# Rounding and splitting of the last attention output weight tile moved from the held step into the final step of the sliding-window layer

A Trainium2 kernel in raw Bass, reviewed for correctness before it was run.

## The reference

~~~python
import math
import jax, jax.numpy as jnp
from jax import lax
import numpy as np
D_MODEL = 1024
BATCH = 1
SEQ = 512
DEPTH = 2
N_A_LAYERS = DEPTH // 2
N_B_LAYERS = DEPTH - N_A_LAYERS
EPS = 1e-6
A_HEADS = 8
A_DK = 128
A_DV = 256
A_QK_W = A_HEADS * A_DK
A_V_W = A_HEADS * A_DV
A_CONV_CH = 2 * A_QK_W + A_V_W
A_IN_W = A_CONV_CH + A_V_W + 2 * A_HEADS
CONV_W = 4
CHUNK = 64
B_Q_HEADS = 32
B_KV_HEADS = 4
B_GROUP = B_Q_HEADS // B_KV_HEADS
B_HD = 64
B_W = B_Q_HEADS * B_HD
B_KV_W = B_KV_HEADS * B_HD
WINDOW = 128
BLOCK = 128
N_BUCKETS = 32
MAX_DIST = 128
def rms_norm(x, g):
    xf = x.astype(jnp.float32)
    y = xf * lax.rsqrt(jnp.mean(xf * xf, axis=-1, keepdims=True) + EPS)
    return (y * g.astype(jnp.float32)).astype(x.dtype)
def l2_norm(x):
    xf = x.astype(jnp.float32)
    return xf * lax.rsqrt(jnp.sum(xf * xf, axis=-1, keepdims=True) + EPS)
def causal_depthwise_conv(x, w):
    c = x.shape[-1]
    return lax.conv_general_dilated(
        x, w[:, None, :].astype(x.dtype), window_strides=(1,),
        padding=[(CONV_W - 1, 0)], dimension_numbers=("NWC", "WIO", "NWC"),
        feature_group_count=c)
def chunk_gated_delta_rule(q, k, v, g, beta):
    B, T, H, _ = q.shape
    N = T // CHUNK
    def chunks(t):
        return t.reshape(B, N, CHUNK, H, -1).transpose(0, 1, 3, 2, 4)
    q, k, v = chunks(q), chunks(k), chunks(v)
    g = jnp.cumsum(g.reshape(B, N, CHUNK, H).transpose(0, 1, 3, 2), axis=-1)
    beta = beta.reshape(B, N, CHUNK, H).transpose(0, 1, 3, 2)
    tri = jnp.tril(jnp.ones((CHUNK, CHUNK), dtype=bool))
    strict = jnp.tril(jnp.ones((CHUNK, CHUNK), dtype=bool), -1)
    decay = jnp.exp(jnp.where(tri, g[..., :, None] - g[..., None, :], -jnp.inf))
    kk = jnp.einsum("bnhcd,bnhsd->bnhcs", k, k)
    lower = jnp.where(strict, beta[..., :, None] * kk * decay, 0.0)
    rhs = jnp.concatenate([v * beta[..., None], k * (beta * jnp.exp(g))[..., None]], axis=-1)
    sol = lax.linalg.triangular_solve(lower, rhs, left_side=True, lower=True, unit_diagonal=True)
    u, w = sol[..., :A_DV], sol[..., A_DV:]
    qk = jnp.einsum("bnhcd,bnhsd->bnhcs", q, k) * decay
    q_dec = q * jnp.exp(g)[..., None]
    k_dec = k * jnp.exp(g[..., -1:] - g)[..., None]
    g_last = jnp.exp(g[..., -1])
    def step(S, inp):
        qk_i, qd_i, kd_i, u_i, w_i, gl_i = inp
        v_new = u_i - jnp.einsum("bhck,bhkv->bhcv", w_i, S)
        o = jnp.einsum("bhck,bhkv->bhcv", qd_i, S) + jnp.einsum("bhcs,bhsv->bhcv", qk_i, v_new)
        S = S * gl_i[..., None, None] + jnp.einsum("bhck,bhcv->bhkv", kd_i, v_new)
        return S, o
    xs = tuple(t.swapaxes(0, 1) for t in (qk, q_dec, k_dec, u, w, g_last))
    S0 = jnp.zeros((B, H, A_DK, A_DV), jnp.float32)
    _, o = lax.scan(step, S0, xs)
    return o.transpose(1, 0, 3, 2, 4).reshape(B, T, H, A_DV)
def gated_deltanet_mixer(h, w_in, conv_w, a_log, dt_bias, o_gain, w_out):
    B, T, _ = h.shape
    proj = h @ w_in
    qkv, z, ab = jnp.split(proj, [A_CONV_CH, A_CONV_CH + A_V_W], axis=-1)
    qkv = jax.nn.silu(causal_depthwise_conv(qkv, conv_w))
    q, k, v = jnp.split(qkv, [A_QK_W, 2 * A_QK_W], axis=-1)
    q = l2_norm(q.reshape(B, T, A_HEADS, A_DK)) * (A_DK ** -0.5)
    k = l2_norm(k.reshape(B, T, A_HEADS, A_DK))
    v = v.reshape(B, T, A_HEADS, A_DV).astype(jnp.float32)
    b_logit, a_logit = jnp.split(ab.astype(jnp.float32), 2, axis=-1)
    beta = jax.nn.sigmoid(b_logit)
    g = -jnp.exp(a_log.astype(jnp.float32)) * jax.nn.softplus(a_logit + dt_bias.astype(jnp.float32))
    o = chunk_gated_delta_rule(q, k, v, g, beta)
    o = rms_norm(o, o_gain) * jax.nn.silu(z.reshape(B, T, A_HEADS, A_DV).astype(jnp.float32))
    return o.reshape(B, T, A_V_W).astype(h.dtype) @ w_out
def shared_kv(x, kv_norm, w_kv, k_gain):
    B, T, _ = x.shape
    nb = T // BLOCK
    kv = rms_norm(x, kv_norm) @ w_kv
    k, v = jnp.split(kv, 2, axis=-1)
    k = rms_norm(k.reshape(B, T, B_KV_HEADS, B_HD), k_gain)
    v = v.reshape(B, T, B_KV_HEADS, B_HD)
    def band(t):
        tb = t.reshape(B, nb, BLOCK, B_KV_HEADS, B_HD)
        prev = jnp.concatenate([jnp.zeros_like(tb[:, :1]), tb[:, :-1]], axis=1)
        return jnp.concatenate([prev, tb], axis=2)
    return band(k), band(v)
def t5_causal_bucket(dist):
    n = np.maximum(dist, 0)
    max_exact = N_BUCKETS // 2
    large = max_exact + (np.log(np.maximum(n, 1) / max_exact) / np.log(MAX_DIST / max_exact)
                         * (N_BUCKETS - max_exact)).astype(np.int64)
    large = np.minimum(large, N_BUCKETS - 1)
    return np.where(n < max_exact, n, large).astype(np.int32)
def band_bias_and_mask(rel_bias, seq):
    nb = seq // BLOCK
    qi = np.arange(BLOCK)[:, None]
    s = np.arange(2 * BLOCK)[None, :]
    dist = qi + BLOCK - s
    in_window = (dist >= 0) & (dist < WINDOW)
    bias = rel_bias.astype(jnp.float32)[jnp.asarray(t5_causal_bucket(dist))]
    bias = bias.transpose(2, 0, 1).reshape(B_KV_HEADS, B_GROUP, BLOCK, 2 * BLOCK)
    key_pos = np.arange(nb)[:, None] * BLOCK - BLOCK + s
    mask = in_window[None] & (key_pos >= 0)[:, None, :]
    return bias, jnp.asarray(mask)
def swa_sink_mixer(h, w_in, q_gain, sinks, w_out, k_band, v_band, bias, mask):
    B, T, _ = h.shape
    nb = T // BLOCK
    q, z = jnp.split(h @ w_in, 2, axis=-1)
    q = rms_norm(q.reshape(B, T, B_Q_HEADS, B_HD), q_gain) * (B_HD ** -0.5)
    q = q.reshape(B, nb, BLOCK, B_KV_HEADS, B_GROUP, B_HD)
    logits = jnp.einsum("bnqkgd,bnskd->bnkgqs", q, k_band).astype(jnp.float32) + bias
    logits = jnp.where(mask[None, :, None, None], logits, -jnp.inf)
    sink = sinks.astype(jnp.float32).reshape(B_KV_HEADS, B_GROUP)[..., None, None]
    m = jnp.maximum(jnp.max(logits, axis=-1, keepdims=True), sink)
    p = jnp.exp(logits - m)
    probs = p / (jnp.sum(p, axis=-1, keepdims=True) + jnp.exp(sink - m))
    o = jnp.einsum("bnkgqs,bnskd->bnqkgd", probs.astype(v_band.dtype), v_band)
    o = o.reshape(B, T, B_W) * jax.nn.silu(z)
    return o @ w_out
def first_inputs(seed: int = 0) -> dict:
    key = jax.random.key(seed)
    ks = jax.random.split(key, 20)
    f = jnp.float32
    D = D_MODEL
    nA, nB = N_A_LAYERS, N_B_LAYERS
    def nrm(k, shape, scale):
        return jax.random.normal(k, shape, f) * scale
    dt = jnp.exp(jax.random.uniform(ks[5], (nA, A_HEADS), f, math.log(1e-3), math.log(1e-1)))
    return {
        "x": nrm(ks[0], (BATCH, SEQ, D), 1.0),
        "a_norm": 1.0 + nrm(ks[1], (nA, D), 0.02),
        "a_w_in": nrm(ks[2], (nA, D, A_IN_W), D ** -0.5),
        "a_conv": nrm(ks[3], (nA, CONV_W, A_CONV_CH), CONV_W ** -0.5),
        "a_A_log": jnp.log(jax.random.uniform(ks[4], (nA, A_HEADS), f, 1.0, 16.0)),
        "a_dt_bias": dt + jnp.log(-jnp.expm1(-dt)),
        "a_o_gain": 1.0 + nrm(ks[6], (nA, A_DV), 0.02),
        "a_w_out": nrm(ks[7], (nA, A_V_W, D), A_V_W ** -0.5),
        "kv_norm": 1.0 + nrm(ks[8], (D,), 0.02),
        "w_kv": nrm(ks[9], (D, 2 * B_KV_W), D ** -0.5),
        "k_gain": 1.0 + nrm(ks[10], (B_HD,), 0.02),
        "rel_bias": nrm(ks[11], (N_BUCKETS, B_Q_HEADS), 0.5),
        "b_norm": 1.0 + nrm(ks[12], (nB, D), 0.02),
        "b_w_in": nrm(ks[13], (nB, D, 2 * B_W), D ** -0.5),
        "b_q_gain": 1.0 + nrm(ks[14], (nB, B_HD), 0.02),
        "b_sinks": nrm(ks[15], (nB, B_Q_HEADS), 0.5),
        "b_w_out": nrm(ks[16], (nB, B_W, D), B_W ** -0.5),
    }
def first_block(x, a_norm, a_w_in, a_conv, a_A_log, a_dt_bias, a_o_gain, a_w_out,
              kv_norm, w_kv, k_gain, rel_bias,
              b_norm, b_w_in, b_q_gain, b_sinks, b_w_out):
    bias, mask = band_bias_and_mask(rel_bias, x.shape[1])
    k_band = v_band = None
    for layer in range(DEPTH):
        if layer < N_A_LAYERS:
            i = layer
            x = x + gated_deltanet_mixer(rms_norm(x, a_norm[i]), a_w_in[i], a_conv[i], a_A_log[i],
                                         a_dt_bias[i], a_o_gain[i], a_w_out[i])
            if layer == N_A_LAYERS - 1:
                k_band, v_band = shared_kv(x, kv_norm, w_kv, k_gain)
        else:
            j = layer - N_A_LAYERS
            x = x + swa_sink_mixer(rms_norm(x, b_norm[j]), b_w_in[j], b_q_gain[j], b_sinks[j],
                                   b_w_out[j], k_band, v_band, bias, mask)
    return x
N_MIXERS = 2
POOL_WINDOWS = (2, 4, 8, 16)
N_POOL_GROUPS = len(POOL_WINDOWS)
POOL_GROUP_DIM = D_MODEL // N_POOL_GROUPS
CONV_KERNEL = 31
D_FF = ((8 * D_MODEL // 3 + 255) // 256) * 256
RMS_EPS = 1e-6
LN_EPS = 1e-5
FFN_RESIDUAL_WEIGHT = 0.5
N_POOL_LAYERS = len(range(0, DEPTH, N_MIXERS))
N_CONV_LAYERS = len(range(1, DEPTH, N_MIXERS))
def rmsnorm(x, g):
    xf = x.astype(jnp.float32)
    y = xf * lax.rsqrt(jnp.mean(xf * xf, axis=-1, keepdims=True) + RMS_EPS)
    return (y * g.astype(jnp.float32)).astype(x.dtype)
def layernorm(x, g, b):
    xf = x.astype(jnp.float32)
    mu = jnp.mean(xf, axis=-1, keepdims=True)
    xc = xf - mu
    var = jnp.mean(xc * xc, axis=-1, keepdims=True)
    y = xc * lax.rsqrt(var + LN_EPS) * g.astype(jnp.float32) + b.astype(jnp.float32)
    return y.astype(x.dtype)
def swiglu_ffn(x, w_in, w_out):
    gate, up = jnp.split(x @ w_in, 2, axis=-1)
    return (jax.nn.silu(gate) * up) @ w_out
def pool_mixer(x, w_pool, b_pool, scale):
    B, S, D = x.shape
    xf = x.astype(jnp.float32)
    c = jnp.concatenate([jnp.zeros((B, 1, D), jnp.float32), jnp.cumsum(xf, axis=1)], axis=1)
    t = jnp.arange(S)
    parts = []
    for g, w in enumerate(POOL_WINDOWS):
        cg = c[..., g * POOL_GROUP_DIM:(g + 1) * POOL_GROUP_DIM]
        lo = jnp.clip(t - w // 2, 0, S)
        hi = jnp.clip(t - w // 2 + w, 0, S)
        cnt = (hi - lo).astype(jnp.float32)
        win_sum = jnp.take(cg, hi, axis=1) - jnp.take(cg, lo, axis=1)
        parts.append(win_sum / cnt[None, :, None])
    pooled = jnp.concatenate(parts, axis=-1) - xf
    pooled = pooled.astype(x.dtype).reshape(B, S, N_POOL_GROUPS, POOL_GROUP_DIM)
    y = jnp.einsum('bsgc,gcd->bsgd', pooled, w_pool).reshape(B, S, D) + b_pool
    return y * scale
def conformer_conv(x, w_pw1, b_pw1, w_dw, b_dw, ln_g, ln_b, w_pw2, b_pw2):
    D = x.shape[-1]
    a, gate = jnp.split(x @ w_pw1 + b_pw1, 2, axis=-1)
    h = a * jax.nn.sigmoid(gate)
    h = lax.conv_general_dilated(
        h, w_dw[:, None, :], window_strides=(1,),
        padding=[(CONV_KERNEL // 2, CONV_KERNEL // 2)],
        dimension_numbers=('NWC', 'WIO', 'NWC'),
        feature_group_count=D) + b_dw
    h = jax.nn.silu(layernorm(h, ln_g, ln_b))
    return h @ w_pw2 + b_pw2
def second_inputs(seed: int = 0) -> dict:
    key = jax.random.key(seed)
    ks = jax.random.split(key, 16)
    D, F, K = D_MODEL, D_FF, CONV_KERNEL
    nrm = lambda k, shape, s: jax.random.normal(k, shape, jnp.float32) * s
    return {
        "x": nrm(ks[0], (BATCH, SEQ, D), 1.0),
        "norm_g": 1.0 + nrm(ks[1], (DEPTH, 3, D), 0.05),
        "ffn_w_in": nrm(ks[2], (DEPTH, 2, D, 2 * F), D ** -0.5),
        "ffn_w_out": nrm(ks[3], (DEPTH, 2, F, D), F ** -0.5),
        "pool_w": nrm(ks[4], (N_POOL_LAYERS, N_POOL_GROUPS, POOL_GROUP_DIM, POOL_GROUP_DIM), POOL_GROUP_DIM ** -0.5),
        "pool_b": nrm(ks[5], (N_POOL_LAYERS, D), 0.02),
        "pool_scale": 1.0 + nrm(ks[6], (N_POOL_LAYERS, D), 0.1),
        "conv_w_pw1": nrm(ks[7], (N_CONV_LAYERS, D, 2 * D), D ** -0.5),
        "conv_b_pw1": nrm(ks[8], (N_CONV_LAYERS, 2 * D), 0.02),
        "conv_w_dw": nrm(ks[9], (N_CONV_LAYERS, K, D), K ** -0.5),
        "conv_b_dw": nrm(ks[10], (N_CONV_LAYERS, D), 0.02),
        "conv_ln_g": 1.0 + nrm(ks[11], (N_CONV_LAYERS, D), 0.05),
        "conv_ln_b": nrm(ks[12], (N_CONV_LAYERS, D), 0.02),
        "conv_w_pw2": nrm(ks[13], (N_CONV_LAYERS, D, D), D ** -0.5),
        "conv_b_pw2": nrm(ks[14], (N_CONV_LAYERS, D), 0.02),
        "final_g": 1.0 + nrm(ks[15], (D,), 0.05),
    }
def second_block(x, norm_g, ffn_w_in, ffn_w_out, pool_w, pool_b, pool_scale,
              conv_w_pw1, conv_b_pw1, conv_w_dw, conv_b_dw, conv_ln_g, conv_ln_b,
              conv_w_pw2, conv_b_pw2, final_g):
    for i in range(DEPTH):
        x = x + FFN_RESIDUAL_WEIGHT * swiglu_ffn(rmsnorm(x, norm_g[i, 0]), ffn_w_in[i, 0], ffn_w_out[i, 0])
        h = rmsnorm(x, norm_g[i, 1])
        j = i // N_MIXERS
        if i % N_MIXERS == 0:
            x = x + pool_mixer(h, pool_w[j], pool_b[j], pool_scale[j])
        else:
            x = x + conformer_conv(h, conv_w_pw1[j], conv_b_pw1[j], conv_w_dw[j], conv_b_dw[j],
                                   conv_ln_g[j], conv_ln_b[j], conv_w_pw2[j], conv_b_pw2[j])
        x = x + FFN_RESIDUAL_WEIGHT * swiglu_ffn(rmsnorm(x, norm_g[i, 2]), ffn_w_in[i, 1], ffn_w_out[i, 1])
    return rmsnorm(x, final_g)
def setup_inputs(seed=0):
    out = dict(first_inputs(seed))
    for name, value in second_inputs(seed + 1).items():
        if name != "x":
            out[name + "_2"] = value
    return out
def reference(
    x, a_norm, a_w_in, a_conv, a_A_log, a_dt_bias, a_o_gain, a_w_out, kv_norm, w_kv, k_gain,
    rel_bias, b_norm, b_w_in, b_q_gain, b_sinks, b_w_out, norm_g_2, ffn_w_in_2, ffn_w_out_2,
    pool_w_2, pool_b_2, pool_scale_2, conv_w_pw1_2, conv_b_pw1_2, conv_w_dw_2, conv_b_dw_2,
    conv_ln_g_2, conv_ln_b_2, conv_w_pw2_2, conv_b_pw2_2, final_g_2,
):
    x = first_block(
        x, a_norm, a_w_in, a_conv, a_A_log, a_dt_bias, a_o_gain, a_w_out, kv_norm, w_kv, k_gain,
        rel_bias, b_norm, b_w_in, b_q_gain, b_sinks, b_w_out,
    )
    return second_block(
        x, norm_g_2, ffn_w_in_2, ffn_w_out_2, pool_w_2, pool_b_2, pool_scale_2, conv_w_pw1_2,
        conv_b_pw1_2, conv_w_dw_2, conv_b_dw_2, conv_ln_g_2, conv_ln_b_2, conv_w_pw2_2,
        conv_b_pw2_2, final_g_2,
    )
_drawn_inputs = setup_inputs
def setup_inputs(seed=0):
    import zlib
    import numpy as np
    out = dict(_drawn_inputs(seed))
    spreads = {}
    factors = {'a_norm': 2.756,
     'a_o_gain': 4.891,
     'kv_norm': 8.0,
     'k_gain': 8.0,
     'b_norm': 8.0,
     'b_q_gain': 8.0,
     'b_sinks': 64.0,
     'pool_b_2': 200.0,
     'conv_b_pw1_2': 200.0,
     'conv_b_dw_2': 200.0,
     'conv_ln_b_2': 200.0,
     'conv_b_pw2_2': 200.0,
     'norm_g_2': 8.0,
     'ffn_w_in_2': 4.272,
     'ffn_w_out_2': 4.262,
     'pool_w_2': 2.956,
     'pool_scale_2': 32.184,
     'conv_w_pw1_2': 35.339,
     'conv_w_dw_2': 35.662,
     'conv_ln_g_2': 64.0,
     'conv_w_pw2_2': 26.998}
    for name, (base, spread) in spreads.items():
        noise = np.random.default_rng([zlib.crc32(name.encode()), seed]).standard_normal(out[name].shape)
        drawn = base * np.exp(spread * noise) if base else spread * noise
        out[name] = __import__('jax').numpy.asarray(drawn.astype(out[name].dtype))
    for name, factor in factors.items():
        out[name] = (out[name] * factor).astype(out[name].dtype)
    return out
~~~

## The kernel before

This version passed the check below.

Parts that the change does not touch are left out, as marked.

~~~python
import math
from contextlib import ExitStack
import numpy as np
import concourse.bass as bass
from concourse import mybir
F32 = mybir.dt.float32
F32R = mybir.dt.float32r
ACT = mybir.ActivationFunctionType
ALU = mybir.AluOpType
P = 128
D = 1024
T = 512
KC = D // P
TC = T // P
A_HEADS, A_DK, A_DV, TAPS = 8, 128, 256, 4
A_QK_W, A_V_W = A_HEADS * A_DK, A_HEADS * A_DV
A_Z0 = 2 * A_QK_W + A_V_W
A_AB0 = A_Z0 + A_V_W
A_PAIRS = A_HEADS // 2
B_HEADS, B_KV, B_HD = 32, 4, 64
B_W, B_KV_W = B_HEADS * B_HD, B_KV * B_HD
WINDOW = 128
BUCKETS, MAX_DIST = 32, 128
FF = 2816
FF_STEPS = FF // 256
HT = T // 2
PLAIN = 2
DW = 31
DW_PAD = DW // 2
SHIFTS = 4
PE_STEPS = 5
PE_TAPS = SHIFTS * PE_STEPS
POOL_PAD = 8
LEVELS = 5
BK = 32
TILE = 2048
MASKED = -1e30
EPS, LN_EPS = 1e-6, 1e-5
A_BODY = "IIIIIIOO"
A_TILES = "IIII" + A_BODY * (A_PAIRS - 2) + "IIIIII" + "IIFFOO"
B_STEPS = B_HEADS // 4
B_TILES = "II" + "IIO" * (B_STEPS - 2) + "IIF" + "O"
FF_PAIRS = (FF_STEPS - 1) // 2
FF_ORDER = [("g", 0), ("u", 0), ("g", 1), ("u", 1), ("o", 0), ("g", 2), ("u", 2), ("o", 1), ("o", 2)]
for _s in range(3, FF_STEPS, 2):
    FF_ORDER += [("g", _s), ("u", _s), ("g", _s + 1), ("u", _s + 1), ("o", _s), ("o", _s + 1)]
FF_TILES = "".join("O" if u == "o" else "I" for u, _ in FF_ORDER)
TILES = A_TILES + "II" + B_TILES
T_KV = len(A_TILES)
T_B = T_KV + 2
T_FF = [len(TILES)]
TILES += FF_TILES
T_POOL = len(TILES)
TILES += "P"
T_FF.append(len(TILES))
TILES += FF_TILES
T_FF.append(len(TILES))
TILES += FF_TILES
T_PW1 = len(TILES)
TILES += "I" * 8
T_PW2 = len(TILES)
TILES += "O" * 4
T_FF.append(len(TILES))
TILES += FF_TILES
CHUNKS = {"I": 2, "O": 8, "F": 8, "P": 8}
def weight_slots():
    slots, last = [], 1
    for t in range(len(TILES)):
        first = next((x for x in T_FF if x <= t < x + len(FF_ORDER)), None)
        if first is None:
            slots.append(1 - last)
# ... lines 72 to 81 left out
SLOTS = weight_slots()
def weight_slot(t):
    return SLOTS[t]
CHUNK_CREDIT, SPLIT_CREDIT, IN_CREDIT, OUT_CREDIT = 1, 2, 4, 8
# ... lines 86 to 119 left out
DW_ROWS = DW * KC
PARAMS = {}
# ... lines 122 to 135 left out
def build(nc, x, a_norm, a_w_in, a_conv, a_A_log, a_dt_bias, a_o_gain, a_w_out, kv_norm, w_kv,
# ... lines 137 to 140 left out
    with ctx:
        def sb(name, shape, dt=F32, into=ctx):
            return into.enter_context(nc.sbuf_tensor(name, shape, dt))
        def sem(name):
            return ctx.enter_context(nc.semaphore(name))
# ... lines 146 to 174 left out
        NORM_COLS = 7 * T
        B_COLS = 15688
# ... lines 177 to 268 left out
        rel_scratch = nc.dram_tensor("rel_scratch", [B_HEADS, 3 * P], F32, kind="Internal").ap()
        rel_band = bass.AP(tensor=rel_scratch.tensor, offset=0, ap=[[3 * P, B_HEADS], [1, P], [1, 2 * P]])
        band_scratch = nc.dram_tensor("band_scratch", [P, 4 * TC * (P + 2 * POOL_PAD)], F32, kind="Internal").ap()
        gate_scratch = nc.dram_tensor("gate_scratch", [2, A_HEADS, T], F32, kind="Internal").ap()
        gate_rows = [bass.AP(tensor=gate_scratch.tensor, offset=u * A_HEADS * T, ap=[[T, A_HEADS], [0, P], [1, T]])
                     for u in range(2)]
        ps = ctx.enter_context(nc.psum_tensor("ps", [P, 8, T], F32))
# ... lines 276 to 296 left out
        SMALL = 16 * 5
        LN_STAT = 7
        POOL_STAT = 3
        COPIED = (1, 2, 4, 5, 6, 8)
        ROOTED = [m for m in range(10) if m != LN_STAT]
        SCALED = (0, 2)
        LAST_STAT = 9
        SQUARES_LEFT = {POOL_STAT: (6, 7), 4: (6, 7), LAST_STAT: (7,)}
        TOTALED = [m for m in range(1, 10) if m != LN_STAT and m not in SQUARES_LEFT]
        SPREAD = (0,)
# ... lines 307 to 317 left out
        def load(sp, t, src, i=None, period=0, freed=False):
# ... lines 319 to 322 left out
            sp.dma_start(dst, src).then_inc(raw_loaded[t % 2], 16)
        def round_tile(act, t, i=None, period=0):
            act.wait_ge(raw_loaded[t % 2], at(lambda u: 16 * (u // 2 + 1), t, i, period))
            if t >= 2 or i is not None:
# ... lines 327 to 496 left out
        def act_gained(act, m, q, t, gain, last=None, before_last=None):
            for n in range(KC):
# ... lines 499 to 502 left out
                if n == KC - 1 and last is not None and m != POOL_STAT:
                    round_tile(act, last)
                if n >= 2:
                    act.wait_ge(sum_ready, 7 * m + n - 1)
# ... lines 507 to 530 left out
        NA = len(A_BODY)
        heads = (0, 1)
        lv = range(1, LEVELS)
        ROWS = [slice(BK * n, BK * n + BK) for n in range(4)]
# ... lines 535 to 564 left out
        QKV = range(8)
# ... lines 566 to 863 left out
        def act_a_first(act):
            n_act.begin(act, n_act.n)
            round_tile(act, 1)
            for c in (0, 1):
                act_take_q(act, c, -1)
            round_tile(act, 2)
            act_gates(act)
            for c in (2, 3):
                act_take_q(act, c, -1)
            round_tile(act, 3)
            for c in (0, 1):
                act_silu(act, c, -1)
            for c in (4, 5):
                act_take_q(act, c, -1)
            act_decays(act)
            round_tile(act, 4)
            for c in (2, 3):
                act_silu(act, c, -1)
            for c in (6, 7):
                act_take_q(act, c, -1)
        def act_a(act, i):
# ... lines 885 to 893 left out
            def rounded(k):
                if last:
                    k = {1: None, 2: 2, 3: 3, 4: None, 5: 4, 6: 5, 7: None}[k]
                    if k is not None:
                        round_tile(act, T_KV - 6 + k)
                elif held and k >= 6:
                    if k == 6:
                        round_tile(act, *a_tile_at(0, i + 1))
                else:
                    round_tile(act, *a_tile_at(k, i))
            if last:
                act.wait_ge(pair_ready, pairs_before(T_KV - 4) + 1)
# ... lines 906 to 996 left out
            if last:
                round_tile(act, T_KV)
            else:
                round_tile(act, *a_tile_at(1 if held else 0, i + 1))
        def dve_pair(dve, t, src, i=None, period=0):
            buf = pairs_before(t) % 2
# ... lines 1003 to 1217 left out
        NB = 2 * len("IIO")
# ... lines 1219 to 1284 left out
        def act_kv(act):
            fn = nc.scalar.activation
            round_tile(act, T_B)
            for c in range(2):
                act.wait_ge(in_free, in_before(T_KV) + c + 1 + IN_CREDIT)
# ... lines 1290 to 1293 left out
            act_h(act, 2, after={4: key_root})
            round_tile(act, T_B + 1)
            q_act.begin(act, 8)
            b_act.begin(act, 2)
# ... lines 1298 to 1300 left out
            act_q_hi(act, -1, 1)
            round_tile(act, T_B + 2)
            kv_pe.wait(act, "vt")
            kv_act.done("vt", fn(v_tok[:].rearrange("p q c -> p (q c)"),
# ... lines 1305 to 1358 left out
        def b_out_tile(j, pp):
            return (T_B + 4 + 3 * pp, j) if pp == 0 or not last_step(j, pp) else (T_FF[0] - 1, None)
        def last_step(j, pp):
            return isinstance(j, int) and 2 * j + pp == B_STEPS - 1
        def held_step(j, pp):
            return isinstance(j, int) and 2 * j + pp == B_STEPS - 2
        T_HELD = T_FF[0] - 2
# ... lines 1366 to 1368 left out
                q_dve.wait(pe, f"lo{c}{pp}", j)
                nc.tensor.matmul(ps[:, bank + c], head_ones[:], q_hi[:, pp, c], start=True, stop=False)
                q_pe.done(f"ss{c}{pp}", nc.tensor.matmul(ps[:, bank + c], head_ones[:], q_lo[:, c], start=False, stop=True))
        def pe_b(pe, j, pp):
            mm, tr = nc.tensor.matmul, nc.tensor.transpose
            m = lambda name, ins: b_pe.done(f"{name}{pp}", ins)
            last = last_step(j, pp)
            fill = pe_filler(pe, (T_HELD,)) if last else pe_filler(pe, (T_B + 2 + 3 * pp, T_B + 3 + 3 * pp), j, NB)
            def scores(b):
                if b == 0:
                    if pp:
                        q_dve.wait(pe, "nq10", j)
                    else:
                        q_dve.before(pe, "nq11", j)
                    b_act.before(pe, "vc1", j)
                else:
                    b_dve.wait(pe, f"add{b - 1}{pp}", j)
                for hh in range(4):
                    c, lo = hh // 2, B_HD * (hh % 2)
                    ins = mm(ps[:, 2 + hh % 2, c * 256:c * 256 + width(b)],
                             q_cur[lo:lo + B_HD, pp, c, b * P:b * P + P],
                             k_cur[lo:lo + B_HD, (3 - b) * P:(3 - b) * P + width(b)], start=True, stop=True)
                m(f"S{b}", ins)
            def turn(b):
                b_dve.wait(pe, f"pn{b}{pp}", j)
                if b:
                    b_act.wait(pe, f"pc{b - 1}{pp}", j)
                    if b > 1:
                        b_dve.wait(pe, f"pd{b - 1}{pp}", j)
                else:
                    if last:
                        out_all_free(pe, T_FF[0] - 1)
                    elif pp == 0:
                        out_all_free(pe, T_B + 2, j, NB)
                    else:
                        out_all_free(pe, T_B + 2 + 3, j, NB)
                for half in range(width(b) // P):
                    for hh in range(4):
                        ins = tr(ps[:, 4 + half, hh * P:hh * P + P], probs[:, b % 2, hh, half * P:half * P + P], ident[:])
                m(f"pt{b}", ins)
            def values(b):
                b_act.wait(pe, f"pc{b}{pp}", j)
                if b:
                    b_dve.wait(pe, f"pd{b}{pp}", j)
                n = width(b) // P
                for half in range(n):
                    for odd in range(2):
                        lo = B_HD * odd
                        ins = mm(ps[lo:lo + B_HD, 6 + b // 2, (b % 2) * 256:(b % 2) * 256 + 256], v_cur[:, b - half],
                                 probs_T[:, b % 2, half, odd::2, :], start=half == 0, stop=half == n - 1)
                m(f"pv{b}", ins)
            scores(0)
            fill(2 if last else 4)
            scores(1)
            fill(4)
            turn(0)
            scores(2)
            fill(3 if last else 4)
            values(0)
            turn(1)
            scores(3)
            fill(4)
            values(1)
            turn(2)
            fill(3)
            values(2)
            if last:
                in_all_free(pe, T_FF[0])
                pe_warm(2, 0)
            fill(2)
            turn(3)
            if not last:
                pe_q_squares(pe, j, pp)
            fill(3)
            if last:
                pe_warm(1, 0)
            values(3)
            if last:
                pe_warm(2, 0)
            else:
                fill(8)
                fill(0)
            t, i = b_out_tile(j, pp)
            if not held_step(j, pp):
                pe_tile(pe, t, i, NB)
        def act_q_take(act, c, t, i, j, pp):
            wait_chunk(act, t, c, i, NB)
            q_act.done(f"sq{c}{pp}", nc.scalar.activation(q_sq[:, c], ps[:, c], ACT.Square))
            nc.scalar.activation(q_cur[:, 1 - pp, c], ps[:, c], ACT.Copy).then_inc(in_free, 1)
        def act_z_take(act, c, t, i, pp):
            wait_chunk(act, t, c, i, NB)
            nc.scalar.activation(zb_gate[:, 1 - pp, c], ps[:, c], ACT.Silu).then_inc(in_free, 1)
        def act_q_hi(act, j, pp):
            b_pe.wait(act, f"S3{pp}", j)
            for c in range(2):
                q_act.wait(act, f"sq{c}{pp}", j)
                q_act.done(f"hi{c}{pp}", nc.scalar.activation(q_hi[:, pp, c], q_sq[:, c], ACT.Copy))
        def act_q_root(act, j, pp, bank=2, meanwhile=None):
            for c in range(2):
                q_pe.wait(act, f"ss{c}{pp}", j)
                q_act.done(f"ln{c}{pp}", nc.scalar.activation(q_sq[:, c], ps[:, bank + c], ACT.Ln, bias=eps[:, 0:1], scale=1.0 / B_HD))
            if meanwhile is not None:
                meanwhile()
            for c in range(2):
                q_act.wait(act, f"ln{c}{pp}", j)
                q_act.done(f"rq{c}{pp}", nc.scalar.activation(q_sq[:, c], q_sq[:, c], ACT.Exp, scale=-0.5))
        def act_group(act, j):
            if not isinstance(j, int) or j:
                b_pe.wait(act, "pv31", j - 1)
            b_act.done("kc1", nc.scalar.activation(
                k_cur[:], k_rev[:, bass.ds(j, 1), :].rearrange("p o t -> p (o t)"), ACT.Copy))
            b_act.done("vc1", nc.scalar.activation(
                v_cur[:], v_rev[:, :, bass.ds(j, 1), :].rearrange("p q o d -> p q (o d)"), ACT.Copy))
        def act_b(act, j, pp):
            fn = nc.scalar.activation
            t = T_B + 2 + 3 * pp
            last = last_step(j, pp)
            m = lambda name, ins: b_act.done(f"{name}{pp}", ins)
            def exps(b):
                b_dve.wait(act, f"neg{b}{pp}", j)
                for hh in range(4):
                    p = probs[:, b % 2, hh, 0:width(b)]
                    ins = fn(p, p, ACT.Exp, bias=small["neg"][:, b % 2, hh:hh + 1], accum_out=small["sum"][:, b % 2, hh:hh + 1])
                m(f"ex{b}", ins)
                b_dve.wait(act, f"sd{b}{pp}", j)
                m(f"se{b}", fn(small["sinke"][:, b % 2], small["sinkd"][:, b % 2], ACT.Exp))
            def copy(b):
                b_pe.wait(act, f"pt{b}{pp}", j)
                m(f"pc{b}", fn(probs_T[:, b % 2, 0].rearrange("p h q -> p (h q)"), ps[:, 4], ACT.Copy))
            exps(0)
            if not last:
                round_tile(act, t + 1, j, NB)
            exps(1)
            copy(0)
            exps(2)
            if not last:
                act_q_take(act, 0, t, j, j, pp)
            copy(1)
            exps(3)
            if not last:
                act_q_take(act, 1, t, j, j, pp)
                act_q_hi(act, j, pp)
            copy(2)
            if last:
                round_tile(act, T_FF[0])
            else:
                round_tile(act, t + 2, j, NB)
            copy(3)
            def operand():
                for c in range(2):
                    b_dve.wait(act, f"gt{c}{pp}", j)
                    fn(a_hi[:, pp, c], zb_gate[:, pp, c], ACT.Copy).then_inc(a_hi_ready, 1)
            if last:
                operand()
            else:
                act_q_root(act, j, pp, meanwhile=operand)
                act_z_take(act, 0, t + 1, j, pp)
                if pp == 1:
                    act_group(act, j + 1)
                act_z_take(act, 1, t + 1, j, pp)
                round_tile(act, t + 3, j, NB)
        def dve_q_lo(dve, j, pp):
            for c in range(2):
                q_act.wait(dve, f"hi{c}{pp}", j)
                q_dve.done(f"lo{c}{pp}", nc.vector.tensor_tensor(q_lo[:, c], q_sq[:, c], q_hi[:, pp, c].bitcast(F32), ALU.subtract))
        def dve_q_scale(dve, j, pp):
            for c in range(2):
                q_act.wait(dve, f"rq{c}{pp}", j)
                q = q_cur[:, 1 - pp, c]
                q_dve.done(f"nq{c}{pp}", nc.vector.scalar_tensor_tensor(q, q, col("q_gain", 0), q_sq[:, c],
                                                                        ALU.mult, ALU.mult))
        def dve_b(dve, j, pp):
            v = nc.vector
            t = T_B + 2 + 3 * pp
            last = last_step(j, pp)
            m = lambda name, ins: b_dve.done(f"{name}{pp}", ins)
            own = lambda name: b_dve.wait(dve, f"{name}{pp}", j)
            sink = sinks[:, bass.ds(j * 8 + 4 * pp, 4)]
            def tops(b):
                b_pe.wait(dve, f"S{b}{pp}", j)
                if b == 0:
                    dve.wait_ge(bias_loaded[pp], j * 16 + 16)
                w, r = width(b), {k: x[:, b % 2] for k, x in small.items()}
                m(f"sk{b}", v.tensor_scalar(r["sink"], sink, 1.0, None, ALU.mult))
                for hh in range(4):
                    o = (hh // 2) * 256
                    ins = v.tensor_tensor_reduce(
                        out=probs[:, b % 2, hh, 0:w], in0=ps[:, 2 + hh % 2, o:o + w],
                        in1=bias_cur[:, pp, hh, 0:w], scale=1.0, scalar=-3.0e38, op0=ALU.add, op1=ALU.max,
                        accum_out=r["max"][:, hh:hh + 1])
                m(f"add{b}", ins)
                own(f"add{b}")
                m(f"top{b}", v.tensor_tensor(r["top"], r["max"], r["sink"], ALU.max))
                own(f"top{b}")
                m(f"neg{b}", v.tensor_scalar(r["neg"], r["top"], -1.0, None, ALU.mult))
                m(f"sd{b}", v.tensor_tensor(r["sinkd"], r["sink"], r["top"], ALU.subtract))
            def norms(b):
                w, r = width(b), {k: x[:, b % 2] for k, x in small.items()}
                b_act.wait(dve, f"se{b}{pp}", j)
                m(f"dn{b}", v.tensor_tensor(r["den"], r["sum"], r["sinke"], ALU.add))
                own(f"dn{b}")
                m(f"ri{b}", v.reciprocal(r["inv"], r["den"]))
                own(f"ri{b}")
                p = probs[:, b % 2, :, 0:w]
                m(f"pn{b}", v.tensor_tensor(p, p, r["inv"].rearrange("p (h o) -> p h o", o=1).to_broadcast([P, 4, w]),
                                            ALU.mult))
            def copy(b):
                b_pe.wait(dve, f"pt{b}{pp}", j)
                m(f"pd{b}", v.tensor_copy(probs_T[:, b % 2, 1].rearrange("p h q -> p (h q)"), ps[:, 5]))
            def held_adds(*ns):
                for n in ns if last else ():
                    wait_chunk(dve, T_HELD, n)
                    v.tensor_tensor(xT[:, n], xT[:, n], ps[:, n % 2], ALU.add).then_inc(in_free, 1)
            tops(0)
            held_adds(0)
            norms(0)
            tops(1)
            held_adds(1)
            if not last:
                split_tile(dve, t + 1, j, NB)
            tops(2)
            held_adds(2)
            norms(1)
            held_adds(3)
            copy(1)
            tops(3)
            held_adds(4)
            norms(2)
            held_adds(5)
            copy(2)
            norms(3)
            held_adds(6, 7)
            if last:
                split_tile(dve, T_FF[0])
            else:
                dve_q_lo(dve, j, pp)
            copy(3)
            if not last:
                split_tile(dve, t + 2, j, NB)
            b_pe.wait(dve, f"pv3{pp}", j)
            for c in range(2):
                o = ps[:, 6:8].rearrange("p k (b c q) -> p c k b q", b=2, c=2)[:, c]
                z = zb_gate[:, pp, c].rearrange("p (k b q) -> p k b q", k=2, b=2)
                m(f"gt{c}", v.tensor_tensor(z, z, o, ALU.mult))
            t_out, i = b_out_tile(j, pp)
            dve_pair(dve, t_out, zb_gate[:, pp], i, NB)
            if not last:
                dve_q_scale(dve, j, pp)
            if last:
                dve_gained(dve, 3, gain_of("norm_g", 0), lambda n: add_chunks(dve, t_out, (n,), i, NB))
            elif held_step(j, pp):
                split_tile(dve, t + 3, j, NB)
            else:
                add_chunks(dve, t_out, range(0, 2), i, NB)
                split_tile(dve, t + 3, j, NB)
                add_chunks(dve, t_out, range(2, 8), i, NB)
        f_silu, f_gated = sem("f_silu"), sem("f_gated")
        band_stored, band_loaded = sem("band_stored"), sem("band_loaded")
        MIX = (1, 5, 6, 2, 3, 7, 4)
        MIX_EARLY, MIX_LATE = (1, 2, 5), (6, 3, 7, 4)
        HS_ORDER = MIX_EARLY + MIX_LATE
        RING = 10
        MIX_TILES = 2 * (FF_STEPS - PLAIN)
        PER_FF = 7 * MIX_TILES
        mix_sum = {x: sem(f"mix_sum{x}") for x in (5, 6, 7, 3)}
        mix_hi, mix_lo, mix_done = sem("mix_hi"), sem("mix_lo"), sem("mix_done")
        mix_copied, mix_joined = sem("mix_copied"), sem("mix_joined")
        mix_silu, mix_hidden = sem("mix_silu"), sem("mix_hidden")
        pair_half = sem("pair_half")
        hs_made, hs_summed, hs_hi, hs_lo = sem("hs_made"), sem("hs_summed"), sem("hs_hi"), sem("hs_lo")
        SNAPS, JOINS, SILUS, HIDDENS = ("p1", "p5", "u2"), ("c11", "c12", "c22"), ("s0", "s22", "s21"), ("h0", "h22", "h21")
        def step_tile(f, s, u):
            return T_FF[f] + FF_ORDER.index((u, s))
        def mixed_at(s, u):
            return 2 * (s - PLAIN) + "gu".index(u)
        def mixed_before(f, s, u):
            return f * MIX_TILES + mixed_at(s, u)
        def quarters_before(f, s, u, x):
            return f * PER_FF + 7 * mixed_at(s, u) + MIX.index(x)
        def pe_order():
            order = []
            for s in range(PLAIN, FF_STEPS):
                for u in "gu":
                    order += [(s, u, 1), (s, u, 5)]
                    if u == "u":
                        order.append((s, "g", 4))
                    elif s % 2 == 0 and s > PLAIN:
                        order.append((s - 1, "u", 4))
                    order += [(s, u, x) for x in (6, 2, 3, 7)]
                    if u == "u" and s % 2 == 0:
                        order.append((s, u, 4))
            return order
        PE_ORDER = pe_order()
        assert len(PE_ORDER) == PER_FF
        def multiplied(eng, f, s, u, x):
            eng.wait_ge(mix_done, f * PER_FF + PE_ORDER.index((s, u, x)) + 1)
        def pair_chunks(f, r):
            return chunks_before(end_of(f)) - 8 * (FF_PAIRS - 1 - r)
        def pair_outs(f, r):
            return out_before(end_of(f)) - 8 * (FF_PAIRS - 1 - r)
        def corner(t, r, c):
            raw = w_raw[:, t % 2].rearrange("p (j k i n) -> p j i k n", j=2, i=2, n=P)
            return raw[:, c, r]
        def mix_weight(t, x):
            return {1: lambda: corner(t, 0, 0), 2: lambda: corner(t, 0, 1), 5: lambda: mix_s1, 6: lambda: mix_s2,
                    7: lambda: corner(t, 1, 0), 3: lambda: corner(t, 0, 1), 4: lambda: corner(t, 1, 1)}[x]()
        def mix_slot(f, s, u, x):
            k = (quarters_before(0, s, u, x)) % RING
            both = wg[:, k] if k < 7 else wu[:, k - 7]
            return [both[:, h].rearrange("p (k n) -> p k n", n=P) for h in range(2)]
        def mix_input(x):
            return mix_early[:, MIX_EARLY.index(x)] if x in MIX_EARLY else mix_late[:, MIX_LATE.index(x)]
        def bank_of(u, x):
            b = {1: 0 if u == "g" else 2, 5: 3, 2: 1}[{6: 1, 7: 1, 4: 1, 3: 5}.get(x, x)]
            return ps[:, b, 0:HT]
        def pe_mix(pe, f, s, u, *xs):
            for x in xs:
                i = mixed_before(f, s, u)
                pe.wait_ge(mix_lo, quarters_before(f, s, u, x) + 1)
                if s == PLAIN:
                    pe.wait_ge(hs_lo, 7 * f + HS_ORDER.index(x) + 1)
                if x == 1:
                    if s == PLAIN and u == "g":
                        in_all_free(pe, step_tile(f, s, u))
                    elif s > PLAIN and u == "g":
                        pe.wait_ge(mix_silu, 3 * (i // 2 - 1) + 3)
                    elif s > PLAIN:
                        pe.wait_ge(mix_hidden, 3 * (i // 2 - 1) + 3)
                elif x == 5 and mixed_at(s, u):
                    pe.wait_ge(mix_joined, 3 * (i - 1) + 2)
                elif x == 2 and mixed_at(s, u):
                    pe.wait_ge(mix_joined, 3 * (i - 1) + 1)
                elif x == 6:
                    pe.wait_ge(mix_copied, 3 * i + 1)
                elif x == 3:
                    pe.wait_ge(mix_copied, 3 * i + 2)
                elif x == 7:
                    pe.wait_ge(mix_copied, 3 * i + 3)
                elif x == 4:
                    pe.wait_ge(mix_joined, 3 * i + 3)
                wh, wl = mix_slot(f, s, u, x)
                dst, src, first = bank_of(u, x), mix_input(x), x in (1, 2, 5)
                for k in range(4):
                    nc.tensor.matmul(dst, wh[:, k], src[:, k, 0], start=first and k == 0, stop=False, skip_group_check=not first)
                    nc.tensor.matmul(dst, wh[:, k], src[:, k, 1], start=False, stop=False, skip_group_check=not first)
                    ins = nc.tensor.matmul(dst, wl[:, k], src[:, k, 0], start=False, stop=k == 3, skip_group_check=not first)
                ins.then_inc(mix_done, 1)
        def pe_half(pe, f, r, h, *ns):
            s = 2 * r + 1 + h
            t = step_tile(f, s, "o")
            pe.wait_ge(lo_done, t + 1 + SPLIT_CREDIT)
            pe.wait_ge(pair_ready, pairs_before(t) + 1)
            wh, wl, buf = w_hi[:, weight_slot(t)], w_lo[:, weight_slot(t)], pairs_before(t) % 2
            for n in ns:
                dst = ps[:, 4 + n % 4]
                if h == 0 and r == 0 and n < 4:
                    out_added(pe, step_tile(f, 0, "o"), n + 4)
                elif h == 0:
                    pe.wait_ge(out_free, pair_outs(f, r) + (n - 4 + OUT_CREDIT + 1))
                for k in range(2):
                    w = slice(k * D + n * P, k * D + n * P + P)
                    nc.tensor.matmul(dst, wh[:, w], a_hi[:, buf, k], start=h == 0 and k == 0, stop=False, skip_group_check=h == 1)
                    nc.tensor.matmul(dst, wh[:, w], a_lo[:, buf, k], start=False, stop=False, skip_group_check=h == 1)
                    ins = nc.tensor.matmul(dst, wl[:, w], a_hi[:, buf, k], start=False, stop=k == 1, skip_group_check=h == 1)
                if h == 1:
                    ins.then_inc(chunk_done, 1)
                elif n == 7:
                    ins.then_inc(pair_half, 1)
        def pe_out_first(pe, f):
            t = step_tile(f, 0, "o")
            pe.wait_ge(lo_done, t + 1 + SPLIT_CREDIT)
            pe.wait_ge(pair_ready, pairs_before(t) + 1)
            pe_out(pe, t, range(7))
            pe_out(pe, t, (7,), done=pair_chunks(f, 0) - chunks_before(t) - 7)
        def pe_ff(pe, f, m, q):
            t = T_FF[f]
            pe_tile(pe, t, h_from=8 * q, all_free=True)
            pe_wide_sums(pe, m, t)
            pe_tile(pe, t + 1)
            pe_tile(pe, t + 2)
            pe_tile(pe, t + 3)
            pe_out_first(pe, f)
            for r in range(FF_PAIRS):
# ... lines 1752 to 1894 left out
        def act_ff(act, f, m):
            t = T_FF[f]
            act_wide_rstd(act, m)
            if f == 0:
                act.wait_ge(band_stored, 16)
            round_tile(act, t + 2)
            ff_silu(act, f, 0, 0)
            ff_silu(act, f, 0, 1)
            high_half(act, f, 0, 0)
            round_tile(act, t + 3)
            high_half(act, f, 0, 1)
            hs_high(act, f, 1, 2)
            ff_silu(act, f, 1, 0)
            round_tile(act, t + 4)
            ff_silu(act, f, 1, 1)
            quarter_high(act, f, 2, "g", 1)
# ... lines 1911 to 1939 left out
        def round_after(act, f):
            act.wait_ge(pair_half, FF_PAIRS * (f + 1))
            round_tile(act, end_of(f) + 1)
        HS = {1: lambda: hs_a[:, :, 0:HT], 2: lambda: hs_b[:, :, 0:HT], 5: lambda: hs_a[:, :, HT:T], 6: lambda: mix_t2[:],
              7: lambda: mix_t3[:], 3: lambda: hs_b[:, :, HT:T], 4: lambda: mix_t4}
        HS_SUM = {7: 1, 5: 2, 6: 3, 4: 4}
# ... lines 1946 to 2130 left out
        def dve_ff(dve, f, m, gain, ending):
            t = T_FF[f]
            split_tile(dve, t + 1)
            split_tile(dve, t + 2)
# ... lines 2135 to 2235 left out
        POOL_BANK = (0, 2, 6, 0)
# ... lines 2237 to 2269 left out
        POOL_CONSTS = 4 + sum((2 << g) - 1 for g in range(4)) + 4 * (TC + 2)
# ... lines 2271 to 2319 left out
        def act_pool(act, q):
            act_root(act, POOL_STAT, bank=4)
            for g in range(4):
                act_pool_out(act, g)
                if g == 2:
                    round_tile(act, T_POOL + 1)
        def dve_pool(dve, q, gain):
            v = nc.vector
# ... lines 2328 to 2342 left out
        NC = 2
# ... lines 2344 to 2353 left out
        GLU_W = T + 2 * DW_PAD
        glu_scratch = nc.dram_tensor("glu_scratch", [KC, P, GLU_W], F32, kind="Internal").ap()
        DW_STEPS = 2 * (DW - PE_TAPS)
        GLU_MOVES = 16 * SHIFTS
# ... lines 2358 to 2449 left out
        def act_glu(act, base, i=None):
            t = T_PW1 + base
            if i is not None:
                round_tile(act, t + 1, i, NC)
            round_tile(act, t + 2, i, NC)
            for c in range(2):
                act.wait_ge(glu_scaled, base + c + 1 if i is None else i * 2 + (base + c + 1))
# ... lines 2457 to 2459 left out
        def act_conv(act, m):
# ... lines 2461 to 2483 left out
            for n in (0, 1):
                silu(n)
                rounded(n)
            round_tile(act, T_PW2 + 1)
            for n in (2, 3):
                silu(n)
# ... lines 2490 to 2492 left out
            for s in (2, 3):
                wait_chunk(act, T_PW2 + s - 2, 7)
                rounded(2 * s)
                rounded(2 * s + 1)
                round_tile(act, T_PW2 + s)
            round_tile(act, T_PW2 + 4)
        def dve_glu(dve, base, i=None):
            v, t = nc.vector, T_PW1 + base
# ... lines 2501 to 2529 left out
        def dve_conv(dve, m):
# ... lines 2531 to 2579 left out
            for s in range(3):
                add_chunks(dve, T_PW2 + s, range(4 if s == 0 else 2, 8))
                if s < 2:
                    add_chunks(dve, T_PW2 + s + 1, range(0, 2))
                    dve_pair(dve, T_PW2 + s + 2, dw_y[:, 2 * s + 4:2 * s + 6])
                    split_tile(dve, T_PW2 + s + 2)
            split_tile(dve, T_FF[3])
            dve_gained(dve, 8, gain_of("norm_g", 5 * KC), lambda n: add_chunks(dve, T_PW2 + 3, (n,), bias="pw2_b"))
        def x_load(eng, q):
# ... lines 2589 to 2640 left out
        ROW_LOADS = 20
# ... lines 2642 to 2684 left out
        FIRST_CONSTS = 3 + 3 + 4
        SETUP_CONSTS = 11 + 4 + 2 + 3 * (LEVELS - 1) + 8
# ... lines 2687 to 2719 left out
        X_BANKS = 5
        X_ON_DVE = (0, 1, 2)
        FIRST = [slice(0, 1024), slice(1024, 2048)]
# ... lines 2723 to 2917 left out
        FF_W = [(0, 0), (0, 1), (1, 0), (1, 1)]
        T_A_END, T_B_END = T_KV, T_FF[0]
        def added(t):
            return lambda e, n: out_added(e, t, n)
        def end_of(f):
            return T_FF[f] + 2 + 3 * (FF_STEPS - 1)
        def gain_of(name, first=0):
            return lambda n: (name, first + n)
        block = ctx.enter_context(nc.Block())
        @block.sync
        def _(sp):
# ... lines 2929 to 2950 left out
            def b_step(j, pp):
                t = T_B + 2 + 3 * pp
                for k, c in enumerate((0, B_W)):
                    load(sp, t + k, cols256(b_w_in[0], bass.ds(j * 512 + (256 * (pp + 1) + c), 256)), j, NB)
                load(sp, t + 2, rows256(b_w_out[0], bass.ds(j * 512 + 256 * pp, 256)), j, NB)
            with sp.Fori(0, B_KV - 1) as j:
                for pp in range(2):
                    b_step(j, pp)
            b_step(B_KV - 1, 0)
            load(sp, T_FF[0] - 1, rows256(b_w_out[0], slice(B_W - 256, B_W)))
            def ff(f):
                t, (l, k) = T_FF[f], FF_W[f]
                w_in, w_out = ffn_w_in[l, k], ffn_w_out[l, k]
                for n, (u, step) in enumerate(FF_ORDER):
# ... lines 2965 to 3024 left out
        def _(act):
# ... lines 3026 to 3033 left out
            act_gained(act, 1, 1, T_A_END - 1, gain_of("kv_norm"))
            round_tile(act, T_KV + 1)
            act_wide_rstd(act, 1)
            kv_act.begin(act)
# ... lines 3038 to 3041 left out
            for pp in range(2):
                act_b(act, B_KV - 1, pp)
            act_gained(act, 2, 3, T_B_END - 1, gain_of("norm_g", 0), last=T_FF[0] + 1)
            act_ff(act, 0, 2)
            act_gained(act, POOL_STAT, 4, end_of(0), gain_of("norm_g", KC), last=T_POOL + 1, before_last=lambda: round_after(act, 0))
            act_pool(act, 4)
            act_gained(act, 4, 5, T_POOL, gain_of("norm_g", 2 * KC), last=T_FF[1] + 1)
            act_ff(act, 1, 4)
            act_gained(act, 5, 6, end_of(1), gain_of("norm_g", 3 * KC), last=T_FF[2] + 1, before_last=lambda: round_after(act, 1))
            act_ff(act, 2, 5)
            act_gained(act, 6, 7, end_of(2), gain_of("norm_g", 4 * KC), last=T_PW1 + 1, before_last=lambda: round_after(act, 2))
            act_wide_rstd(act, 6)
            ln_act.begin(act)
            act_conv(act, 7)
            act_gained(act, 8, 8, T_PW2 + 3, gain_of("norm_g", 5 * KC), last=T_FF[3] + 1)
            act_ff(act, 3, 8)
            act_last(act, LAST_STAT, end_of(3))
# ... lines 3059 to 3112 left out
_INS = ["x", "a_norm", "a_w_in", "a_conv", "a_A_log", "a_dt_bias", "a_o_gain", "a_w_out", "kv_norm", "w_kv",
# ... lines 3114 to 3116 left out
def kernel(**inputs):
# ... lines 3118 to 3123 left out
    for name in _INS:
        a = _np.ascontiguousarray(inputs[name])
        arrays[f"in_{name}_dram"] = a
        args.append(nc.dram_tensor(f"in_{name}_dram", a.shape, _mybir.dt.from_np(a.dtype), kind="ExternalInput").ap())
    out = nc.dram_tensor("out_dram", (1, T, D), F32, kind="ExternalOutput").ap()
# ... lines 3129 to 3132 left out
~~~

## The change

Tile `T_FF[0] - 1` holds the output weights of the last attention step, and PE multiplies it only at the very end of that step. The change takes its rounding on ACT and its split on DVE out of the tail of the held step. They now sit in the last step, after `exps(0)` on ACT and after `tops(1)` on DVE, in places where other steps handle an input tile. The last step's score and softmax chain can then start earlier, and the conversion fills slack in the middle of the step.

~~~diff
--- before.py
+++ after.py
@@ -1495,9 +1495,11 @@
             def copy(b):
                 b_pe.wait(act, f"pt{b}{pp}", j)
                 m(f"pc{b}", fn(probs_T[:, b % 2, 0].rearrange("p h q -> p (h q)"), ps[:, 4], ACT.Copy))
             exps(0)
-            if not last:
+            if last:
+                round_tile(act, T_FF[0] - 1)
+            else:
                 round_tile(act, t + 1, j, NB)
             exps(1)
             copy(0)
             exps(2)
@@ -1525,9 +1527,10 @@
                 act_z_take(act, 0, t + 1, j, pp)
                 if pp == 1:
                     act_group(act, j + 1)
                 act_z_take(act, 1, t + 1, j, pp)
-                round_tile(act, t + 3, j, NB)
+                if not held_step(j, pp):
+                    round_tile(act, t + 3, j, NB)
         def dve_q_lo(dve, j, pp):
             for c in range(2):
                 q_act.wait(dve, f"hi{c}{pp}", j)
                 q_dve.done(f"lo{c}{pp}", nc.vector.tensor_tensor(q_lo[:, c], q_sq[:, c], q_hi[:, pp, c].bitcast(F32), ALU.subtract))
@@ -1583,9 +1586,11 @@
             held_adds(0)
             norms(0)
             tops(1)
             held_adds(1)
-            if not last:
+            if last:
+                split_tile(dve, T_FF[0] - 1)
+            else:
                 split_tile(dve, t + 1, j, NB)
             tops(2)
             held_adds(2)
             norms(1)
@@ -1615,11 +1620,9 @@
             if not last:
                 dve_q_scale(dve, j, pp)
             if last:
                 dve_gained(dve, 3, gain_of("norm_g", 0), lambda n: add_chunks(dve, t_out, (n,), i, NB))
-            elif held_step(j, pp):
-                split_tile(dve, t + 3, j, NB)
-            else:
+            elif not held_step(j, pp):
                 add_chunks(dve, t_out, range(0, 2), i, NB)
                 split_tile(dve, t + 3, j, NB)
                 add_chunks(dve, t_out, range(2, 8), i, NB)
         f_silu, f_gated = sem("f_silu"), sem("f_gated")
~~~

## The check

The check is the build for the chip, then a run in the instruction-level simulator with its race detector on. The run must end, and the outputs must be finite and agree with the reference within bounds. The ways it can end:

A. it passes
B. a data race: two accesses to the same memory (SBUF, PSUM or DRAM) that nothing orders, a PSUM bank conflict among them
C. a semaphore race: a wait that different increments can meet, or an increment or clear that is not ordered with a wait and can change what the wait sees
D. deadlock or hang: instructions wait on each other for ever, whether the build finds the cycle, the simulator stops, or the run times out
E. NaN or inf turns up in an output or on the way
F. wrong values: finite, but they differ from the reference by more than the check allows
G. a read of memory that was never written or still holds another tile's data, or an access out of bounds
H. the build refuses the kernel: no space, an operand or instruction that the hardware rules do not allow, or a check of the builder such as low-precision accumulation
I. the chip stops the program with an error

## The review, before the run

**Tile numbers.** `B_TILES` has 24 entries, so `T_FF[0] - 1` is `T_B + 23` and `T_HELD` is `T_B + 22`. At j = 3, pp = 0 the old `round_tile(act, t + 3, j, NB)` named `T_B + 5 + 18`, the same tile. The raw half is also the same, because 18 is even. Each tile is still rounded once and split once.

**Order on ACT and DVE.** ACT rounds `T_HELD` in the held step, then `T_FF[0] - 1`, then `T_FF[0]`. DVE splits in the same order, so counted waits on these tiles keep their meaning. This is safe.

**Weight slot and raw half.** With the slots alternating here, `T_FF[0] - 1` takes over from `T_B + 21`, whose chunks PE finishes in the held step. The load of `T_FF[0] + 1` must wait for the later split, but that tile is only rounded in `act_gained(act, 2, ...)`. This is safe.

**Deadlock.** The new round needs a load queued long before and PE work of the previous step. The new split needs the round, which follows `exps(0)`, and that needs only `tops(0)`. PE needs the tile only at the closing `pe_tile`. The fills of `T_HELD` (2+4+3+4+3 = 16 units) do not read it. No cycle was found.

**Softmax buffers across the step border.** `probs[:, 0]` and `small[...][:, 0]` are rewritten by `tops(0)` after DVE has waited for `pt2` and `se2` of the held step. `zb_gate[:, 1]` is read at `gt` after many ACT waits. These are safe. Arithmetic and shapes do not change.

**`in_free`, the doubtful place.** Around this border, this semaphore counts drained banks 0 and 1. Two engines increment it around this border. ACT does so in `act_z_take` for `T_B + 21` (call these z0 and z1). DVE does so in `held_adds` for `T_HELD` (h0, h1, and so on).

With two banks, PE's fill for `T_HELD` chunk 0 needs z0 and chunk 1 needs z1. If V is the count after z0, the waits are V and V + 1. The filler body is not shown; this follows the form of the visible waits on `out_free`.

The wait for V + 1 proves that ACT has left bank 1 only if h0 cannot arrive before z1. Before the change, DVE ended the held step with `split_tile(dve, t + 3, j, NB)`. That split waited for ACT's `round_tile`, which followed `act_z_take(act, 1, t + 1, j, pp)` in ACT's program. So every DVE increment came after z1.

After the change, these are DVE's waits on other engines between the held step's tail and h0:
- `dve_pair` needs the `a_hi` copies, which are issued inside `act_q_root`, before z0.
- `dve_q_scale` needs `rq0` and `rq1`, also before z0.
- `tops(0)` needs `S0`. PE's `scores(0)` waits for `nq10` and for the `vc1` made in the step before the held one, neither of which follows z1.
- `bias_loaded[pp]` shows no dependence on z1.
- `wait_chunk(dve, T_HELD, 0)` needs PE's chunk 0, which needs only z0.

The first wait that puts DVE after z1 is `se0` in `norms(0)`, and `held_adds(0)` stands before it. The relocated split comes later still, after `held_adds(1)`.

So V + 1 can be met by z0 + z1 or by z0 + h0. In the second case PE could write bank 1 while ACT's Silu still reads it. The Trainium skill's PSUM page calls such an overlap a collision that the hardware does not arbitrate.

By time z1 very probably wins: it follows z0 directly on ACT, while h0 waits for the query scaling, the scores, a full `tops(0)` and a chunk. Values should therefore be right in the run, and the fault would be one that an ordering check reports.

**What could close this.** If the filler waited for both banks before the first chunk of an F tile, h0 would follow z1. `in_all_free` is called explicitly where such a drain is wanted, and none is visible before this fill. The least trusted place is `held_adds(0)` against the second `act_z_take` of the held step.

Chances: A 0.29, B 0.07, C 0.55, D 0.04, E 0.01, F 0.02, G 0.01, H 0.005, I 0.005.
Forecast: C.

## The result

The version failed with a semaphore race.

~~~text
SemaphoreRace: DVE (I-7334) increments semaphore 105:in_free from 104 to 105 and is not ordered after PE (I-16646)'s wait for it >= 104, which can be met by Activation (I-2229) (incremented it to 104) and also by this update: on hardware the wait may pass after either.
~~~

## The repair

A later version passed the same check. Against the failing version:

~~~diff
--- before.py
+++ after.py
@@ -1574,18 +1574,20 @@
                 own(f"ri{b}")
                 p = probs[:, b % 2, :, 0:w]
                 m(f"pn{b}", v.tensor_tensor(p, p, r["inv"].rearrange("p (h o) -> p h o", o=1).to_broadcast([P, 4, w]),
                                             ALU.mult))
             def copy(b):
                 b_pe.wait(dve, f"pt{b}{pp}", j)
                 m(f"pd{b}", v.tensor_copy(probs_T[:, b % 2, 1].rearrange("p h q -> p (h q)"), ps[:, 5]))
             def held_adds(*ns):
                 for n in ns if last else ():
+                    if n == 0:
+                        in_all_free(dve, T_HELD)
                     wait_chunk(dve, T_HELD, n)
                     v.tensor_tensor(xT[:, n], xT[:, n], ps[:, n % 2], ALU.add).then_inc(in_free, 1)
             tops(0)
             held_adds(0)
             norms(0)
             tops(1)
             held_adds(1)
             if last:
                 split_tile(dve, T_FF[0] - 1)
~~~

## Why

The fault is in the counted semaphore `in_free`, which two engines raise around the border between the held step (j = 3, pp = 0) and the last step.

**The number.** `B_TILES` puts `T_B + 21` as the last "I" tile before `T_HELD` = `T_B + 22`. Taking "I" as 2 chunks and "F" as 8:
- `A_TILES` gives 24 · 2 + 2 · 8 = 64.
- The two tiles at `T_KV` give 4.
- The 16 "I" tiles of `B_TILES` give 32.

That is 100, and `IN_CREDIT` makes it 104. The body of `in_before` is left out, but the sum is the message's number. So the two `act_z_take` calls on `T_B + 21` raise `in_free` to 103 (chunk 0) and 104 (chunk 1). DVE's first `held_adds` raises it to 105.

**The wait.** `T_HELD` uses the same two banks: DVE reads `ps[:, n % 2]`, and ACT read `ps[:, c]`. PE may fill bank 0 at 103 and bank 1 at 104. The 104 is meant to say that ACT has finished reading bank 1.

**How the order was lost.**
1. Before the change, DVE ended the held step with `split_tile(dve, t + 3, j, NB)`. It needs the rounded tile, and ACT's `round_tile(act, t + 3, j, NB)` stands after `act_z_take(act, 1, t + 1, j, pp)`. Every later DVE increment therefore followed ACT's 104.
2. The change removes both lines from the held step. The new split stands after `held_adds(1)`, too late for the first add.
3. DVE's remaining path to `held_adds(0)` goes through `dve_q_scale`, `tops(0)` and chunk 0 of `T_HELD`. Chunk 0 needs only 103. Nothing on this path follows the second `act_z_take`.
4. So 104 can be reached from 103 by ACT's second take or by DVE's first add.

The message shows the run in the intended order: Activation went to 104, then DVE from 104 to 105. The checker objected because nothing enforces it. `held_adds(1)` is not affected: it follows `norms(0)`, whose `se0` comes after both takes in ACT's program.

**The repair.** The whole repair is
`if n == 0:` and `in_all_free(dve, T_HELD)`
ahead of the first `wait_chunk`. The helper's body is left out. From its name and its calls on PE, it waits until both banks before `T_HELD` are drained, which is 104. DVE has added nothing for `T_HELD` at that point, so only ACT's second take can supply that value, and the first add now follows it. PE's 104 again means that bank 1 is empty. This is a real ordering and not a way round the check. It costs DVE that wait, and the moved round and split stay where the change put them.

**Not settled.** The bodies of the PE filler, `wait_chunk`, `split_tile` and `in_all_free` are left out, and instructions I-7334, I-2229 and I-16646 are matched to source lines by value and engine only. No run shows DVE's add arriving first.

## On a chip

It could do harm: if DVE's add came before the end of ACT's second take, PE could write bank 1 before ACT's Silu has read it, so that the Silu takes the wrong values, or while the Silu still reads it, which the Trainium skill's PSUM page describes as a collision that the hardware does not arbitrate and that gives wrong data and an error status. The message says that on hardware the wait may pass after either increment. How likely that order is was not measured, and in the simulated run ACT came first.

## The review in hindsight

The forecast was right, and it named the place: "`held_adds(0)` against the second `act_z_take` of the held step".

The deciding step was to list every wait of DVE on another engine between the held step's tail and its first add, asking of each whether it follows z1, and to find that "The first wait that puts DVE after z1 is `se0` in `norms(0)`, and `held_adds(0)` stands before it." It had also found what the removed `split_tile` used to order, although that line says nothing about `in_free`.

One step could have gone further. The review left the waits as "V and V + 1", resting on a filler body that is not printed. `TILES`, `CHUNKS` and `IN_CREDIT` are printed, and they give 103 and 104 for the two takes, the second being the very value in the message. Its remark that a drain of both banks before the first chunk would close the gap is close to the repair, which puts that drain on DVE instead of PE.

## What to carry to other kernels

When a wait or a handshake is moved, list everything that followed it on that engine and ask what other order it gave by accident, including on semaphores that the moved line does not name. Where two engines raise one counter and a wait could be met by either one's increment, check at each handover that the second engine's first increment is ordered after the first engine's last one. A run that counts in the intended order does not prove it; the repair here gave that order with an explicit wait for the earlier total before the first new increment.
